# A change to a kernel

A Trainium2 kernel in raw Bass. Each change is traced through the code before it is run; then its result is given, and at the end why.

## The inputs

From the reference program:

~~~python
D_MODEL = 1024
BATCH = 1
SEQ = 256
DEPTH = 2
N_MIXERS = 2
N_A_LAYERS = (DEPTH + 1) // 2
N_B_LAYERS = DEPTH // 2
ATT_HEADS = 16
ATT_KV_HEADS = 4
HEAD_DIM = D_MODEL // ATT_HEADS
GROUP = ATT_HEADS // ATT_KV_HEADS
IDX_HEADS = 8
IDX_DIM = 64
TOPK_MAX = 256
Q_BLOCK = 128
ROPE_THETA = 10000.0
Q_COLS = ATT_HEADS * HEAD_DIM
KV_COLS = ATT_KV_HEADS * HEAD_DIM
IQ_COLS = IDX_HEADS * IDX_DIM
IK_COLS = IDX_DIM
IW_COLS = IDX_HEADS
IN_COLS = Q_COLS + 2 * KV_COLS + IQ_COLS + IK_COLS + IW_COLS
RWKV_HEAD = 64
RWKV_HEADS = D_MODEL // RWKV_HEAD
DECAY_LORA = 64
ICL_LORA = 64
GATE_LORA = 160
LNX_EPS = 64e-5
D_FF = 4 * D_MODEL
NORM_EPS = 1e-6
N_MIXERS_2 = 4
CONV_WIDTH = 3
CONV_DIM = D_MODEL
DIL_WINDOWS = (128, 512, 2048)
DIL_RATES = (1, 4, 16)
DIL_HEADS = 8
DIL_HEAD_DIM = D_MODEL // DIL_HEADS
DIL_DIM = DIL_HEADS * DIL_HEAD_DIM
SWA_HALF = 128
SWA_Q_HEADS = 16
SWA_KV_HEADS = 4
SWA_HEAD_DIM = 64
SWA_DIM = SWA_Q_HEADS * SWA_HEAD_DIM
DIFF_HEADS = 8
def setup_inputs(seed=0):
    out = dict(first_inputs(seed))
    for name, value in second_inputs(seed + 1).items():
        if name != "x":
            out[name + "_2"] = value
    return out
def setup_inputs(seed=0):
    import zlib
    import numpy as np
    out = dict(_drawn_inputs(seed))
    spreads = {}
    factors = {'rwkv_w1': 8.0,
     'rwkv_w2': 8.0,
     'rwkv_a0': 3.184,
     'rwkv_a1': 3.501,
     'rwkv_a2': 3.645,
     'rwkv_k_k': 4.519,
     'rwkv_k_a': 4.311,
     'rwkv_r_k': 3.441,
     'rwkv_lnx_w': 7.426,
     'rwkv_lnx_b': 7.47,
     'norm_g_2': 5.55,
     'final_g_2': 2.829}
    for name, (base, spread) in spreads.items():
        noise = np.random.default_rng([zlib.crc32(name.encode()), seed]).standard_normal(out[name].shape)
        drawn = base * np.exp(spread * noise) if base else spread * noise
        out[name] = __import__('jax').numpy.asarray(drawn.astype(out[name].dtype))
    for name, factor in factors.items():
        out[name] = (out[name] * factor).astype(out[name].dtype)
    return out
~~~

## The kernel

This version passes the check below. Parts that the changes do not touch are left out, as marked.

~~~python
from contextlib import ExitStack
import numpy as np
import concourse.bass as bass
from concourse import mybir
F32 = mybir.dt.float32
F32R = mybir.dt.float32r
BF16 = mybir.dt.bfloat16
ACT = mybir.ActivationFunctionType
ALU = mybir.AluOpType
AX = mybir.AxisListType
P = 128
SEQ = 256
TILES = SEQ // P
D = 1024
KT = D // P
# ... lines 16 to 41 left out
RN = 64
PAIRS = D // P
CHUNK = 64
CHUNKS = SEQ // CHUNK
DECAY_SCALE = -float(np.exp(-0.5))
LNX_EPS = 64e-5
LORA, GLORA = 64, 160
# ... lines 49 to 105 left out
def program(nc, A, out):
    parts, parts_bf = shape_constants()
    with ExitStack() as keep:
        def sem(name):
            return keep.enter_context(nc.semaphore(name))
# ... lines 111 to 128 left out
        X = sb("X", [P, TILES, D])
# ... lines 130 to 140 left out
        half_neg = sb("half_neg", [P, 2])
        less_k_a = sb("less_k_a", [P, KT])
        per_head = sb("per_head", [P, SEQ])
        view, at = {}, 0
# ... lines 145 to 148 left out
        at = 0
# ... lines 150 to 164 left out
        def xn_plan(t):
            t("xn_under", [P, 3 * KT * SEQ])
            return t("xn", [P, TILES, D])
        xn = scope(xn_plan)
        def mixer_plan(t):
            g2 = t("g2", [GHALF, 2, D])
            t("act_hi0_lo0_under", [P, 2 * KT * SEQ])
            return dict(g2=g2, vT=t("vT", [P, PAIRS, SEQ]), a=t("a", [P, PAIRS, SEQ]))
        mixer = scope(mixer_plan)
# ... lines 174 to 179 left out
        def dsa_plan(t):
            return dict(
# ... lines 182 to 190 left out
                rden=t("rden", [P, 2, GROUP]), o=t("o_dsa", [P, TILES, D]),
                w_idx=t("w_idx", [P, KT, 2 * HD + IDX_HEADS]),
            )
        def mlp_plan(t):
            return dict(relu=t("ff_relu", [P, 2, BLOCK]), sq=t("ff_sq", [P, 2, BLOCK]),
                        mod_w=t("mod_w", [P, 3, D]),
                        mod_all=t("mod_all", [P, 3 * D]),
                        hi=t("ff_hi", [P, 2, 4, SEQ], F32R), lo=t("ff_lo", [P, 2, 4, SEQ], F32R))
        def rwkv_plan(t):
            over = dict(rr=t("rr", [P, PAIRS, SEQ]), k=t("k_r", [P, PAIRS, SEQ]), bk=t("bk", [P, PAIRS, CHUNKS, 2, CHUNK]),
                        uv=t("uv", [P, PAIRS, CHUNKS, 2, RN]), gmid=t("gmid", [GHALF, 2, SEQ]), pc=t("pc", [P, PAIRS, CHUNKS]),
                        v_mean=t("v_mean", [P, PAIRS, CHUNKS]))
            flat = over["bk"][:, :, :, :, :].rearrange("p a c s t -> p (a c s t)")
            over["ka"] = flat[:, 2 * D:4 * D].rearrange("p (a t) -> p a t", t=SEQ)
            over["raw_kk"] = flat[:, 0:2 * D].rearrange("p (a t) -> p a t", t=SEQ)
            over["kk_square"] = over["ka"]
            free = over["uv"][:, :, :, :, :].rearrange("p a c s t -> p (a c s t)")
            over["f_w"], over["f_a"] = (free[:, 2 * D * n:2 * D * (n + 1)].rearrange("p (k t) -> p k t", t=SEQ) for n in range(2))
            over["y"], over["g"] = over["bk"][:, :, :, 0, :], over["bk"][:, :, :, 1, :]
# ... lines 210 to 217 stand in the diff
            return over
        def conv_plan(t):
            return dict(xin=t("xin", [P, 4, SEQ]), t=t("tpad", [P, 4, SEQ + 2]), cv=t("cv", [P, 4, SEQ]),
                        sz=t("sz", [P, 4, SEQ]), y=t("y_conv", [P, 4, SEQ]),
                        tmp=t("gated_conv", [P, 2, BLOCK]))
        def dil_plan(t):
            return dict(qk=t("qk", [P, 2 * DIL_GROUPS * DIL_HEADS, SEQ]), v=t("v_dil", [P, TILES, D]),
                        z=t("z_dil", [P, TILES, D]), xs=t("xs_d", [P, 2, BLOCK]), rot=t("rot_d", [P, 2, BLOCK]))
# ... lines 226 to 230 left out
        S = scope(dsa_plan)
        M = scope(mlp_plan)
        R = scope(rwkv_plan)
        MIXED = (act_f, R["f_w"], R["f_a"], R["rr"], act_f, act_f)
        less = mixer["vT"]
# ... lines 236 to 269 left out
        mod_full, mod_ready = sem("mod_full"), sem("mod_ready")
        up_relu, up_sq, mid_hi, mid_lo = sem("up_relu"), sem("up_sq"), sem("mid_hi"), sem("mid_lo")
# ... lines 272 to 278 stand in the diff
        k_early = sem("k_early")
        lora2_full, lora2_ready, ka_ready, k_ready = (sem(n) for n in ("lora2_full", "lora2_ready", "ka_ready", "k_ready"))
        cum_ready, cum_less, exp_step, decay_ready = (sem(n) for n in ("cum_ready", "cum_less", "exp_step", "decay_ready"))
        v_means, v_step, vT_full, vT_ready, v_centred = (sem(n) for n in ("v_means", "v_step", "vT_full", "vT_ready", "v_centred"))
        glora_full, glora_ready, gain_ready = sem("glora_full"), sem("glora_ready"), sem("gain_ready")
        less_ready = sem("less_k_a_ready")
        b_ready, b_late, operands, operands_late = sem("b_ready"), sem("b_late"), sem("scan_operands"), sem("scan_operands_late")
# ... lines 286 to 311 left out
        HALVES = (slice(0, BLOCK), slice(BLOCK, D))
# ... lines 313 to 318 left out
        def number(base, k, it, turn=8):
            return base + k if it is None else it * turn + (base + k)
        @block.sync
        def _(sp):
            def load(base, k, src, it=None, turn=8):
# ... lines 324 to 327 left out
                if len(src.shape) == 3:
                    dst = dst.rearrange("p (k n) -> p k n", k=src.shape[1])
                sp.dma_start(dst, src).then_inc(loaded[slot], 16)
# ... lines 331 to 392 left out
        def _(pool):
            def root(n, i):
                pool.wait_ge(sums_full, TILES * n + i + 1)
                pool.tensor_tensor(rstd[:, i:i + 1], total[:, i:i + 1], half_neg[:, i:i + 1], ALU.pow).then_inc(rstd_ready, 1)
# ... lines 397 to 399 left out
            def mid_root():
                pool.wait_ge(mid_total, 2)
                pool.tensor_tensor(mid_rstd, mid_sum, half_neg[:, :], ALU.pow).then_inc(mid_rooted, 1)
# ... lines 403 to 426 left out
            def load_lora():
                pool.wait_ge(x_updated, 4)
                pool.memset(R["hT"][:, :, 0:1], 0.0).then_inc(hT_edge, 1)
                for name in ("w1", "a1", "g1"):
                    pool.dma_start(R[name][:], A[f"rwkv_{name}"][0].rearrange("(k p) n -> p k n", p=P)).then_inc(lora_loaded, 16)
                for name, rows in (("w2", slice(0, LORA)), ("a2", slice(LORA, P))):
                    pool.dma_start(R["w2a2"][rows, :], A[f"rwkv_{name}"][0]).then_inc(lora_loaded, 16)
            def load_g2():
                pool.wait_ge(lora_full, 2)
                g2 = A["rwkv_g2"][0]
                pool.dma_start(mixer["g2"][:, :, :], g2.rearrange("(m p) n -> p m n", p=GHALF)).then_inc(g2_loaded, 16)
            halves = (slice(0, RN), slice(RN, P))
            def centre_values(half):
                at = slice(4 * half, 4 * half + 4)
                for h, rows in enumerate((slice(RN, P), slice(0, RN))):
                    v = R["uv"][rows, at, :, h, :].rearrange("p a c n -> p (a c) n")
                    mean = R["v_mean"][rows, at, :].rearrange("p a c -> p (a c)").unsqueeze(2).broadcast_to([RN, 4 * CHUNKS, RN])
                    pool.tensor_tensor(v, v, mean, ALU.add).then_inc(v_centred, 1)
                pool.wait_ge(v_centred, 2 * half + 2)
            def bonus_products(half):
                at = slice(4 * half, 4 * half + 4)
                for h, rows in enumerate(halves):
                    pool.tensor_tensor(R["k"][rows, at, :].rearrange("p a (c t) -> p (a c) t", t=CHUNK),
                                       R["rr"][rows, at, :].rearrange("p a (c t) -> p (a c) t", t=CHUNK),
                                       R["bk"][rows, at, :, 1 - h, :].rearrange("p a c t -> p (a c) t"), ALU.mult).then_inc(bonus_step, 1)
# ... lines 452 to 457 left out
            def late_operands():
                at = slice(4, 8)
                pool.tensor_tensor(R["kk"][:, at, :], R["kk"][:, at, :], R["sg"][:, at, :], ALU.mult)
                pool.tensor_tensor(R["rr"][:, at, :], R["rr"][:, at, :], R["cum"][:, at, :], ALU.mult).then_inc(late_step, 1)
                pool.wait_ge(late_step, 1)
                for h, rows in enumerate(halves):
                    for slot, src in ((h, mixer["a"]), (1 - h, R["k"])):
                        pool.tensor_tensor(R["bk"][rows, at, :, slot, :].rearrange("p a c t -> p (a c) t"),
                                                  src[rows, at, :].rearrange("p a (c t) -> p (a c) t", t=CHUNK),
                                           R["pinv"][rows, at, :].rearrange("p a (c t) -> p (a c) t", t=CHUNK), ALU.mult).then_inc(operands_late, 1)
# ... lines 468 to 475 stand in the diff
                pool.tensor_tensor(R["k"][:, at, :], R["k"][:, at, :], R["ka"][:, at, :], ALU.mult).then_inc(k_ready, 1)
# ... lines 477 to 483 stand in the diff
                weigh_bonus(0)
                pool.wait_ge(decay_ready, 2)
# ... lines 486 to 491 stand in the diff
                pool.wait_ge(glora_ready, 4)
                for pair in range(PAIRS):
                    gained = pool.tensor_scalar(mixer["a"][:, pair, :], glora[:, pair, :], LNX_W[:, pair:pair + 1], None, ALU.mult)
                gained.then_inc(gain_ready, 1)
                for b, u in ((0, 0), (2, 0), (1, 1), (3, 1)):
                    at = slice(2 * b, 2 * b + 2)
                    pool.wait_ge(bonus_taken, 2 * u + b // 2 + 1)
                    for pair in (2 * b, 2 * b + 1):
                        moved = pool.tensor_scalar(mixer["vT"][:, pair, :], mixer["vT"][:, pair, :], LNX_B[:, pair:pair + 1], None, ALU.add)
                    moved.then_inc(late_step, 1)
                    pool.wait_ge(late_step, 2 + 2 * u + b // 2)
                    pool.tensor_tensor(mixer["vT"][:, at, :], mixer["vT"][:, at, :], glora[:, at, :], ALU.mult).then_inc(offset_ready, 1)
                pool.wait_ge(gain_ready, 1)
                for c in range(CHUNKS):
# ... lines 506 to 510 left out
                    pool.tensor_tensor(R["pinv"][:, :, c * CHUNK:(c + 1) * CHUNK], R["y"][:, :, c, :],
                                       mixer["a"][:, :, c * CHUNK:(c + 1) * CHUNK], ALU.mult).then_inc(y_gained, 1)
# ... lines 513 to 516 left out
            pool.memset(half_neg[:, :], -0.5).then_inc(half_ready, 1)
# ... lines 518 to 531 left out
        def _(act):
# ... lines 533 to 547 left out
            def square(src, junk, to, sem_, count):
                act.wait_ge(sem_, count)
                act.activation(junk, src, ACT.Square, scale=D ** -0.5, accum_out=to).then_inc(squared, 1)
# ... lines 551 to 582 left out
            def late_loads():
# ... lines 584 to 587 left out
                for l in range(2):
                    act.dma_start(gate[:, l, :], A["b_mod_2"][l, 2 * D:3 * D].partition_broadcast(P)).then_inc(gate_loaded, 16)
# ... lines 590 to 712 left out
            def rwkv_in():
# ... lines 714 to 718 left out
                def leave(n):
                    act.wait_ge(granule_used, base + PER_BLOCK * (n + 1))
                    c, half = n // 2, n % 2
                    for j in range(2):
                        src = bank[2 * half + j][:, :]
                        if c < 2:
                            at = 4 * half + 2 * j
                            dst, src = R["k" if c == 0 else "rr"][:, at:at + 2, :], src.rearrange("p (k t) -> p k t", k=2)
                            act.activation(dst, src, ACT.Copy).then_inc(rkv_copied, 1)
# ... lines 728 to 740 left out
                for b in range(4):
                    act.wait_ge(turned, 4 * 3 + b + 1)
                    for kk in range(2):
                        kt = 2 * b + kk
                        moved = act.activation(R["hT"][:, kt, 1:SEQ + 1], bank[RKV_TURN[b]][:, kk * SEQ:(kk + 1) * SEQ], ACT.Copy, scale=MIXER[1][:, kt:kt + 1])
# ... lines 746 to 749 left out
                def splits(first, last):
                    for k in range(first, last):
                        split_hi(base, k)
                def keep_a(half):
                    act.wait_ge(less_ready, 1)
                    act.wait_ge(kk_sums, 1)
                    act.wait_ge(lora2_ready, 4 * half + 4)
                    for pair in range(4 * half, 4 * half + 4):
                        kept = act.activation(R["ka"][:, pair, :], mixer["a"][:, pair, :], ACT.Identity, bias=less_k_a[:, pair:pair + 1], scale=K_A[:, pair:pair + 1])
                    kept.then_inc(ka_ready, 1)
                def open_gates(half):
                    for pair in range(4 * half, 4 * half + 4):
                        act.wait_ge(lora2_full, 2 * (pair // 2) + 2)
                        src = slice(pair % 2 * SEQ, (pair % 2 + 1) * SEQ)
                        for j, (bias, dst) in enumerate(((W0, less), (A0, mixer["a"]))):
                            sg = act.activation(dst[:, pair, :], bank[4 + 2 * (pair % 4 // 2) + j][:, src], ACT.Sigmoid, bias=bias[:, pair:pair + 1])
                        sg.then_inc(lora2_ready, 1)
                splits(4, 8)
                leave(0)
                splits(8, 11)
                round_mix(1, (0, 1))
                splits(11, 12)
# ... lines 772 to 774 left out
                act.activation(R["mid"][0:LORA, :], bank[4][0:LORA, 0:SEQ], ACT.Tanh).then_inc(mid_ready, 1)
                act.activation(R["mid"][LORA:P, :], bank[4][LORA:P, 0:SEQ], ACT.Copy).then_inc(mid_ready, 1)
                splits(12, 13)
                round_mix(2, (0, 1))
                splits(13, 14)
                round_mix(2, (2, 3))
                splits(14, 16)
                leave(2)
                splits(16, 18)
                act.wait_ge(kk_made, 1)
                act.activation(R["kk_square"], R["raw_kk"], ACT.Square).then_inc(kk_squared, 1)
                splits(18, 20)
# ... lines 787 to 799 stand in the diff
                at = slice(4 * half, 4 * half + 4)
                act.wait_ge(cum_less, half + 1)
                act.activation(R["sg"][:, at, :], less[:, at, :], ACT.Exp, scale=DECAY_SCALE)
                act.activation(R["pinv"][:, at, :], R["cum"][:, at, :], ACT.Exp, scale=-DECAY_SCALE).then_inc(exp_step, 1)
                act.wait_ge(exp_step, 2 * half + 1)
                act.activation(R["cum"][:, at, :], R["cum"][:, at, :], ACT.Exp, scale=DECAY_SCALE).then_inc(exp_step, 1)
                act.wait_ge(exp_step, 2 * half + 2)
                act.activation(R["pc"][:, at, :], R["cum"][:, at, :].rearrange("p a (c t) -> p a c t", c=CHUNKS)[:, :, :, CHUNK - 1], ACT.Copy).then_inc(decay_ready, 1)
            def root(count):
                act.wait_ge(sums_ready, count)
                act.activation(per_head[:, :], per_head[:, :], ACT.Sqrt).then_inc(rw_root, 1)
            def rwkv_mid():
                for b in range(4):
                    act.wait_ge(glora_full, b + 1)
                    act.activation(glora[:, 2 * b:2 * b + 2, :], bank[b][:, :].rearrange("p (k t) -> p k t", k=2), ACT.Copy).then_inc(glora_ready, 1)
            def copy_values():
                for b in range(4):
                    act.wait_ge(vT_full, b + 1)
                    act.activation(mixer["vT"][:, 2 * b:2 * b + 2, :], bank[4 + b][:, :].rearrange("p (k t) -> p k t", k=2), ACT.Copy).then_inc(vT_ready, 1)
# ... lines 819 to 1012 left out
        def _(dve):
# ... lines 1014 to 1034 left out
            def scale_turned(n, b, dst, g, ready, shift=None, banks=(4, 5, 6, 7)):
                dve.wait_ge(turned, 4 * n + b + 1)
                for kk in range(2):
                    kt = 2 * b + kk
                    src = bank[banks[b]][:, kk * SEQ:(kk + 1) * SEQ]
# ... lines 1040 to 1081 left out
            def add_tile(name, n, i, l=None, tmp=None):
# ... lines 1083 to 1087 left out
                to, src = X[:, i, at], bank[2 * n + i][:, :]
                if l is not None:
# ... lines 1090 to 1092 left out
                    dve.tensor_tensor(tmp[:, i, :], src, gate[:, l, at], ALU.mult).then_inc(x_step, 1)
                    dve.wait_ge(x_step, step + 1)
                    src = tmp[:, i, :]
                dve.tensor_tensor(to, to, src, ALU.add).then_inc(x_updated, 1)
# ... lines 1097 to 1104 left out
            def dsa():
# ... lines 1106 to 1182 left out
                def output(u):
# ... lines 1184 to 1186 left out
                    dve.tensor_tensor(S["o"][:, i, n * SEQ:(n + 1) * SEQ].rearrange("p (c d) -> p c d", c=GROUP),
                                      bank[6 + slot][:, 0:GROUP * HD].rearrange("p (c d) -> p c d", c=GROUP),
                                      S["rden"][:, slot, :].unsqueeze(2).broadcast_to([P, GROUP, HD]), ALU.mult).then_inc(o_ready, 1)
# ... lines 1190 to 1282 left out
            def gate_rows(l, banks=(5, 3)):
                dve.wait_ge(gate_loaded, 32)
                for n, b in enumerate(banks):
# ... lines 1286 to 1291 stand in the diff
                dve.wait_ge(hT_edge, 1)
                def mix_part(pos, *parts):
# ... lines 1294 to 1304 left out
                def splits(first, last):
                    for k in range(first, last):
                        split_lo(base, k)
                def sum_decays(half):
                    at = slice(4 * half, 4 * half + 4)
                    for pair in range(4 * half, 4 * half + 4):
                        dve.wait_ge(lora2_ready, pair + 1)
                        sc = dve.tensor_tensor_scan(R["cum"][:, pair, :], view["keep"], less[:, pair, :], 0.0, ALU.mult, ALU.add)
                    sc.then_inc(cum_ready, 1)
                    dve.wait_ge(cum_ready, half + 1)
                    dve.tensor_tensor(less[:, at, :], R["cum"][:, at, :], less[:, at, :], ALU.subtract).then_inc(cum_less, 1)
# ... lines 1316 to 1327 left out
                splits(4, 6)
                mix_part(1, 0, 1)
                splits(6, 7)
                mix_part(1, 2, 3)
                splits(7, 8)
                mix_part(2, 0, 1, 2, 3)
                mix_part(3, 0, 1)
                splits(8, 9)
# ... lines 1336 to 1338 left out
                splits(9, 10)
                mix_part(3, 3)
                rest_part(1, 2, 3)
                splits(10, 11)
                dve.wait_ge(mix_lo, 4)
                mix_part(4, 0, 1)
                splits(11, 12)
                mix_part(4, 2, 3)
                splits(12, 13)
                rest_part(2, 0, 1, 2, 3)
                splits(13, 14)
                dve.wait_ge(rkv_copied, 4)
                dve.tensor_tensor(R["raw_kk"], R["k"][:, :, :], K_K.unsqueeze(2).broadcast_to([P, PAIRS, SEQ]), ALU.mult).then_inc(kk_made, 1)
                splits(14, 15)
                dve.wait_ge(mix_lo, 12)
                mix_part(5, 0, 1)
                splits(15, 16)
                mix_part(5, 2, 3)
# ... lines 1357 to 1369 stand in the diff
                at = slice(4 * half, 4 * half + 4)
                for h, rows in enumerate((slice(RN, P), slice(0, RN))):
                    dve.tensor_reduce(R["v_mean"][rows, at, :].rearrange("p a c -> p (a c)"),
                                      R["uv"][rows, at, :, h, :].rearrange("p a c n -> p (a c) n"), AX.X, ALU.add).then_inc(v_step, 1)
                dve.wait_ge(v_step, 2 * half + 2)
                dve.tensor_scalar(R["v_mean"][:, at, :], R["v_mean"][:, at, :], -1.0 / RN, None, ALU.mult).then_inc(v_means, 2)
# ... lines 1376 to 1394 stand in the diff
                def pairs_of(b):
# ... lines 1396 to 1417 stand in the diff
                    def done(u, name):
                        dve.wait_ge(sc_dve[u], at_dve(it, name))
# ... lines 1420 to 1423 left out
                    for u in range(2):
# ... lines 1425 to 1428 left out
                        dve.transpose(m.rearrange("p j t -> p (j t)"), n.rearrange("p j t -> p (j t)")).then_inc(sc_dve[u], 1)
                        for w in range(2):
# ... lines 1431 to 1436 stand in the diff
                        product(u, "keys")
                        dve.tensor_tensor(scan[u]["keys"][:, :, :], tiles(4 * u), all_tiles(key_mask), ALU.mult).then_inc(sc_dve[u], 1)
# ... lines 1439 to 1449 left out
                    if it == SCAN_TURNS - 1:
                        for u in range(2):
                            for half in range(2):
# ... lines 1453 to 1455 left out
                                dve.tensor_tensor(mixer["vT"][:, at, :], mixer["vT"][:, at, :], bank[4 * u + 2 + half][:, :].rearrange("p (k t) -> p k t", k=2), ALU.mult).then_inc(bonus_taken, 1)
# ... lines 1457 to 1467 left out
                    for u in range(2):
                        product(u, "solved")
                        pair = 4 * it + 2 * u + 1
                        for h, rows in enumerate(halves):
# ... lines 1472 to 1474 left out
                    for u in range(2):
# ... lines 1476 to 1478 left out
                        r = R["rr"][:, at, CHUNK:SEQ]
                        dve.tensor_tensor(r, r, bank[4 * u + 1][:, 0:6 * CHUNK].rearrange("p (a t) -> p a t", a=2), ALU.add).then_inc(sc_dve[u], 1)
                        product(u, "flow")
                        dve.tensor_tensor(R["kk"][:, at, CHUNK:3 * CHUNK].rearrange("p a (c t) -> p a c t", c=2),
                                          bank[4 * u + 2][:, 0:4 * CHUNK].rearrange("p (a c t) -> p a c t", a=2, c=2),
                                          unit.unsqueeze(1).unsqueeze(1).broadcast_to([P, 2, 2, RN]), ALU.add).then_inc(sc_dve[u], 1)
                        dve.tensor_tensor(R["g"][:, at, 0:3, :], bank[4 * u + 3][:, 0:6 * CHUNK].rearrange("p (a c t) -> p a c t", a=2, c=3),
                                          R["pc"][:, at, 0:3].unsqueeze(3).broadcast_to([P, 2, 3, RN]), ALU.mult).then_inc(sc_dve[u], 1)
            def rwkv_out():
# ... lines 1488 to 1497 left out
                for c in range(1, CHUNKS - 1):
                    dve.wait_ge(chain_full, c)
                    st = state[:, c - 1, :, :]
                    dve.tensor_tensor(st, rows(c - 1), R["pc"][:, :, c:c + 1].broadcast_to([P, PAIRS, RN]), ALU.mult).then_inc(chain_scaled, 1)
# ... lines 1502 to 1507 left out
                dve.wait_ge(var_full, 2)
                dve.tensor_scalar(per_head[:, :], bank[4][:, 0:SEQ], 1.0 / RN, LNX_EPS, ALU.mult, ALU.add).then_inc(sums_ready, 1)
# ... lines 1510 to 1516 stand in the diff
                    dve.wait_ge(mix_hi, 12 + b + 1)
                    dve.tensor_tensor(act_lo[0][at], act_f[at], act_hi[0][at].bitcast(F32), ALU.subtract).then_inc(mix_lo, 1)
                dve.wait_ge(y_gained, CHUNKS)
                for b in range(4):
                    at = slice(2 * b, 2 * b + 2)
                    dve.wait_ge(spread_full, 1)
                    dve.tensor_tensor(act_f[:, at, :], R["pinv"][:, at, :], bank[4 + b][:, :].rearrange("p (k t) -> p k t", k=2), ALU.mult).then_inc(out_step, 1)
                    dve.wait_ge(out_step, b + 1)
                    dve.tensor_tensor(act_f[:, at, :], act_f[:, at, :], mixer["vT"][:, at, :], ALU.add).then_inc(mixed, 1)
# ... lines 1526 to 1658 left out
                dve.wait_ge(rstd_ready, TILES * 4 + i + 1)
                for cols in HALVES:
                    dve.scalar_tensor_tensor(xn[:, i, cols], X[:, i, cols], rstd[:, i:i + 1], scale_row[:, cols], ALU.mult, ALU.mult).then_inc(out_ready, 1)
# ... lines 1662 to 1668 stand in the diff
            conv()
            dilated()
        @block.tensor
        def _(pe):
            def token_tile(i, slot, hi, lo, kts, n, dst, first, last):
                for kk, kt in enumerate(kts):
                    at = slice(kk * n, (kk + 1) * n)
                    x_hi, x_lo = hi[:, kt, i * P:(i + 1) * P], lo[:, kt, i * P:(i + 1) * P]
                    begin, end = first and kk == 0, last and kk == len(kts) - 1
# ... lines 1678 to 1686 left out
            def feature_granule(g, slot, hi, lo, q, banks, groups=range(4), inc=True):
                if inc:
                    pe.wait_ge(lo_ready, g + 1)
                for f in groups:
                    dst = banks[f // 2][:, (f % 2) * SEQ:(f % 2 + 1) * SEQ]
                    for kk in range(2):
                        kt = 2 * q + kk
                        at = slice(kk * BLOCK + f * P, kk * BLOCK + (f + 1) * P)
                        begin = q == 0 and kk == 0 and f % 2 == 0
                        end = q == PER_BLOCK - 1 and kk == 1
# ... lines 1697 to 1709 left out
            def turn(n, src):
                for i in range(TILES):
                    for b in range(4):
                        for kk in range(2):
                            kt = 2 * b + kk
                            mm = pe.transpose(bank[4 + b][:, (kk * TILES + i) * P:(kk * TILES + i + 1) * P],
                                              src[:, i, kt * P:(kt + 1) * P], ident)
# ... lines 1717 to 1934 left out
            def rwkv_in():
# ... lines 1936 to 1940 left out
                def lora_decay_and_rate():
                    pe.wait_ge(mod_ready, 4)
                    pe.wait_ge(mixed, 12)
                    for kt in range(KT):
                        for m, rows in enumerate((slice(0, LORA), slice(LORA, P))):
                            mm = pe.matmul(bank[4][rows, 0:SEQ], R[("w1", "a1")[m]][:, kt, :], MIXED[1 + m][:, kt, :],
# ... lines 1947 to 1956 left out
                def second_lora(half):
                    if half == 0:
                        pe.wait_ge(mid_ready, 2)
                    else:
                        pe.wait_ge(lora2_ready, 4)
                    for pair in range(4 * half, 4 * half + 4):
                        for j, rows in enumerate((slice(0, LORA), slice(LORA, P))):
                            mm = pe.matmul(bank[4 + 2 * (pair % 4 // 2) + j][:, pair % 2 * SEQ:(pair % 2 + 1) * SEQ], R["w2a2"][rows, pair * P:(pair + 1) * P],
                                           R["mid"][rows, :], start=True, stop=True)
                        mm.then_inc(lora2_full, 1)
                pe.wait_ge(lora_loaded, 16 * 5)
                for n in range(6):
# ... lines 1969 to 1974 left out
                    if n == 4:
                        pe.wait_ge(mid_ready, 3)
                        pe.wait_ge(sums_ready, 1)
                    for q in range(PER_BLOCK):
# ... lines 1979 to 1981 left out
                        if c < 2:
                            feature_granule(g, g % RING, hi, lo, q, banks)
# ... lines 1984 to 1989 stand in the diff
                        lora_gate()
                        pe.wait_ge(kk_squared, 1)
# ... lines 1992 to 1997 stand in the diff
                for par in range(2):
                    for g in range(4):
                        mm = pe.matmul(bank[b][32 * g:32 * g + 32, at], head_of[:, par, :], values[:, 2 * g + par, at], start=par == 0, stop=par == 1)
                return mm
            def spread(first):
                for par in range(2):
                    for g in range(4):
                        group = slice(32 * g, 32 * g + 32)
# ... lines 2006 to 2014 stand in the diff
                    for j in range(2):
                        at, dst = slice((2 * b + j) * P, (2 * b + j + 1) * P), bank[b][:, j * SEQ:(j + 1) * SEQ]
                        for m in range(2):
                            mm = pe.matmul(dst, mixer["g2"][:, m, at], R["gmid"][:, m, :], start=m == 0, stop=m == 1)
                    mm.then_inc(glora_full, 1)
            def turn_values():
                for b in range(4):
                    pe.wait_ge(kk_ready, b + 1)
                    for j in range(2):
                        for c in range(CHUNKS):
                            for h, rows in enumerate(halves):
                                values = halves[1 - h]
# ... lines 2027 to 2029 left out
            def scan_loop():
                tiles = [(p, c, h) for p in range(2) for c in range(CHUNKS) for h in range(2)]
                for it in range(SCAN_TURNS):
# ... lines 2033 to 2036 left out
                    def kk(u, p, c, h):
                        return R["kk"][halves[h], 4 * it + 2 * u + p, c * CHUNK:(c + 1) * CHUNK]
                    def bk(u, p, c, h, slot):
                        return R["bk"][halves[h], 4 * it + 2 * u + p, c, slot, :]
                    def tile(u, name, p, c, h):
                        return scan[u][name][halves[h], 4 * p + c, :]
                    def each(u, b, left, right):
                        for p, c, h in tiles:
                            at = (4 * p + c) * CHUNK
                            mm = pe.matmul(bank[4 * u + b][halves[h], at:at + CHUNK], left(u, p, c, h), right(u, p, c, h), start=True, stop=True)
# ... lines 2047 to 2053 left out
                    def B(u, p, c, h):
                        return bk(u, p, c, h, h)
                    for u in range(2):
                        if it == 0:
                            pe.wait_ge(operands, u + 1)
# ... lines 2059 to 2143 left out
                    for u in range(2):
                        def both(p, c, h):
                            return R["uv"][:, 4 * it + 2 * u + p, c, h, :]
                        def keys(p, c, h):
                            return scan[u]["tok"][:, 4 * p + c, h * RN:(h + 1) * RN]
                        def removed(p, c, h):
                            return scan[u]["keys"][halves[h], 4 * p + c, :]
                        def put(b, n, h, left, right):
                            return pe.matmul(bank[4 * u + b][halves[h], n * CHUNK:(n + 1) * CHUNK], left, right, start=True, stop=True)
# ... lines 2153 to 2163 left out
                        for p, c, h in tiles:
                            if c:
                                mm = put(1, 3 * p + c - 1, h, removed(p, c, h), scan[u]["reads"][halves[h], 4 * p + c, h, :])
                        mm.then_inc(sc_pe[u], 1)
                        for p, c, h in tiles:
                            if 1 <= c < CHUNKS - 1:
                                mm = put(2, 2 * p + c - 1, h, removed(p, c, h), keys(p, c, h)[halves[h], :])
                        mm.then_inc(sc_pe[u], 1)
            def rwkv_out():
                def chunk_products(b, left, right):
                    for pair in range(PAIRS):
                        for at in halves:
                            mm = pe.matmul(bank[b][at, pair * RN:(pair + 1) * RN], left(at, pair), right(at, pair), start=True, stop=True)
# ... lines 2177 to 2184 left out
                for c in range(1, CHUNKS):
                    if c > 1:
                        pe.wait_ge(chain_ready, c - 1)
                    if c < CHUNKS - 1:
                        chunk_products(c - 1, chunk(R["kk"], c), states(c)).then_inc(chain_full, 1)
                    if c > 2:
                        pe.wait_ge(y_ready, c - 2)
                    chunk_products(2 + c % 2, states(c), chunk(R["rr"], c)).then_inc(y_full, 1)
# ... lines 2193 to 2199 stand in the diff
                    for q in range(PER_BLOCK):
                        if n == 0:
                            pe.wait_ge(mix_lo, 12 + q + 1)
# ... lines 2203 to 2207 left out
            def conv():
# ... lines 2209 to 2212 left out
                for half in range(2):
                    for n, (left, count) in enumerate(((conv_x, 1), (conv_t, 1), (conv_b, 1), (conv_z, 2))):
# ... lines 2215 to 2320 left out
~~~

## The check

Each version is built for the chip and then run in the instruction-level simulator with its race detector on. The run must end, and the outputs must be finite and agree with the reference within bounds. A version can fail by a data race, a semaphore race, a deadlock, NaN or inf, wrong values, a read of memory that it has not written, or a refusal by the build. The simulator fills memory that was never written with NaN and refuses most reads of bytes that still belong to an earlier tile.

## Change 1, to the kernel above

~~~diff
--- before.py
+++ after.py
@@ -210,8 +210,10 @@
             with ExitStack() as s:
                 t2 = room(s)
                 over.update(hT=t2("hT", [P, KT, SEQ + 1]), xx=t2("xx", [P, KT, SEQ]),
-                            w1=t2("w1", [P, KT, LORA]), a1=t2("a1", [P, KT, LORA]), w2a2=t2("w2a2", [P, D]),
+                            w1=t2("w1", [P, KT, LORA]), a1=t2("a1", [P, KT, LORA]),
                             mid=t2("mid", [P, SEQ]), g1=t2("g1", [P, KT, GLORA]))
+                t2("w2a2_under", [P, 7 * D - KT * (2 * SEQ + 1 + 2 * LORA + GLORA) - SEQ])
+                over["w2a2"] = t2("w2a2", [P, D])
             for n in ("kk", "pinv", "cum", "sg"):
                 over[n] = t(n, [P, PAIRS, SEQ])
             over["state"] = over["cum"][:, 0:4, :].rearrange("p a t -> p (a t)").rearrange("p (s a n) -> p s a n", s=2, a=PAIRS)
@@ -272,7 +274,6 @@
         ff_opened = sem("ff_opened")
         hT_edge, shifted, mixed, mix_hi, mix_lo = (sem(n) for n in ("hT_edge", "shifted", "mixed", "mix_hi", "mix_lo"))
         hT_ready, rkv_copied, lora_full, mid_ready = (sem(n) for n in ("hT_ready", "rkv_copied", "lora_full", "mid_ready"))
-        kk_inverse = sem("kk_inverse")
         kk_made, kk_squared, kk_sums, kk_spread, kk_ready = (sem(n) for n in ("kk_made", "kk_squared", "kk_sums", "kk_spread", "kk_ready"))
         sums_ready, rw_root, rw_inverse = sem("head_sums_ready"), sem("head_roots"), sem("head_inverses")
         square_step = sem("square_rstd_step")
@@ -468,8 +469,6 @@
             def rwkv():
                 at = slice(4, 8)
                 load_g2()
-                pool.wait_ge(sums_ready, 1)
-                pool.tensor_tensor(per_head[:, :], per_head[:, :], half_neg[:, 0:1].broadcast_to([P, SEQ]), ALU.pow).then_inc(kk_inverse, 1)
                 pool.wait_ge(operands, 2)
                 pool.wait_ge(ka_ready, 2)
                 pool.wait_ge(kk_made, 1)
@@ -477,7 +476,7 @@
                 pool.wait_ge(kk_ready, 4)
                 pool.tensor_tensor(mixer["a"][:, at, :], mixer["a"][:, at, :], R["kk"][:, at, :], ALU.mult).then_inc(b_late, 1)
                 pool.wait_ge(b_late, 1)
-                pool.wait_ge(v_means, 4)
+                pool.wait_ge(v_means, 2)
                 pool.wait_ge(vT_full, 4)
                 centre_values(0)
                 bonus_products(0)
@@ -486,6 +485,7 @@
                 pool.wait_ge(k_ready, 1)
                 late_operands()
                 pool.wait_ge(operands_late, 4)
+                pool.wait_ge(v_means, 4)
                 centre_values(1)
                 bonus_products(1)
                 weigh_bonus(1)
@@ -787,13 +787,15 @@
                 leave(3)
                 act.wait_ge(lora_full, 2)
                 act.activation(R["gmid"][:, :, :], bank[0][0:GHALF, :].rearrange("p (m t) -> p m t", m=2), ACT.Sigmoid).then_inc(mid_ready, 1)
+                root(1)
                 open_gates(0)
                 keep_a(0)
-                splits(20, 24)
+                splits(20, 21)
+                decays(0)
+                splits(21, 24)
                 leave(4)
                 open_gates(1)
                 keep_a(1)
-                decays(0)
                 leave(5)
                 decays(1)
             def decays(half):
@@ -1286,6 +1288,7 @@
                     dve.wait_ge(mod_full, 4 * l + 3 + n)
                     to = gate[:, l, n * BLOCK:(n + 1) * BLOCK]
                     dve.tensor_tensor(to, to, bank[b][:, :], ALU.add).then_inc(mod_ready, 1)
+            halves = (slice(0, RN), slice(RN, P))
             def rwkv_in():
                 base = STREAM["rkv"]
                 hT, xx = R["hT"], R["xx"]
@@ -1357,13 +1360,26 @@
                 splits(16, 20)
                 dve.wait_ge(kk_sums, 1)
                 dve.tensor_scalar(per_head[:, :], bank[1][:, 0:SEQ], 1e-24, None, ALU.max).then_inc(sums_ready, 1)
+                invert(1)
                 sum_decays(0)
-                splits(20, 22)
+                splits(20, 21)
+                for b in range(4):
+                    final_kk(b)
+                dve.wait_ge(kk_ready, 2)
+                at = slice(0, 4)
+                dve.tensor_tensor(mixer["a"][:, at, :], mixer["a"][:, at, :], R["kk"][:, at, :], ALU.mult).then_inc(b_ready, 1)
+                splits(21, 22)
                 dve.wait_ge(ka_ready, 1)
-                at = slice(0, 4)
                 dve.tensor_tensor(R["k"][:, at, :], R["k"][:, at, :], R["ka"][:, at, :], ALU.mult).then_inc(k_early, 1)
                 splits(22, 24)
+                dve.wait_ge(decay_ready, 1)
+                dve.wait_ge(b_ready, 1)
+                dve.wait_ge(k_early, 1)
+                dve.wait_ge(kk_ready, 4)
+                early_operands(0)
+                dve.wait_ge(lora2_full, 8)
                 sum_decays(1)
+                early_operands(1)
                 means(0)
             def means(half):
                 dve.wait_ge(rkv_copied, 10 + 2 * half)
@@ -1376,19 +1392,19 @@
             def invert(n):
                 dve.wait_ge(rw_root, n)
                 dve.reciprocal(per_head[:, :], per_head[:, :]).then_inc(rw_inverse, 1)
-            halves = (slice(0, RN), slice(RN, P))
+            def early_operands(u):
+                at = slice(2 * u, 2 * u + 2)
+                for h, rows in enumerate(halves):
+                    for slot, src in ((h, mixer["a"]), (1 - h, R["k"])):
+                        dve.tensor_tensor(R["bk"][rows, at, :, slot, :].rearrange("p a c t -> p (a c) t"),
+                                          src[rows, at, :].rearrange("p a (c t) -> p (a c) t", t=CHUNK),
+                                          R["pinv"][rows, at, :].rearrange("p a (c t) -> p (a c) t", t=CHUNK), ALU.mult)
+                dve.tensor_tensor(R["kk"][:, at, :], R["kk"][:, at, :], R["sg"][:, at, :], ALU.mult)
+                dve.tensor_tensor(R["rr"][:, at, :], R["rr"][:, at, :], R["cum"][:, at, :], ALU.mult).then_inc(operands, 1)
             def final_kk(b):
                 at = slice(2 * b, 2 * b + 2)
                 dve.wait_ge(kk_spread, 1)
                 dve.tensor_tensor(R["kk"][:, at, :], R["raw_kk"][:, at, :], bank[4 + b][:, :].rearrange("p (k t) -> p k t", k=2), ALU.mult).then_inc(kk_ready, 1)
-            def rwkv_mid():
-                at = slice(0, 4)
-                final_kk(0)
-                final_kk(1)
-                dve.wait_ge(kk_ready, 2)
-                dve.tensor_tensor(mixer["a"][:, at, :], mixer["a"][:, at, :], R["kk"][:, at, :], ALU.mult).then_inc(b_ready, 1)
-                final_kk(2)
-                final_kk(3)
             def scan_loop():
                 def tiles(b, n=8):
                     return bank[b][:, 0:n * CHUNK].rearrange("p (j t) -> p j t", t=CHUNK)
@@ -1396,22 +1412,6 @@
                     return bank[b][:, :].rearrange("p (c s t) -> p c s t", c=CHUNKS, s=2)
                 def all_tiles(mask):
                     return mask.unsqueeze(1).broadcast_to([P, 8, CHUNK])
-                def early_operands(u):
-                    at = slice(2 * u, 2 * u + 2)
-                    for h, rows in enumerate(halves):
-                        for slot, src in ((h, mixer["a"]), (1 - h, R["k"])):
-                            dve.tensor_tensor(R["bk"][rows, at, :, slot, :].rearrange("p a c t -> p (a c) t"),
-                                              src[rows, at, :].rearrange("p a (c t) -> p (a c) t", t=CHUNK),
-                                              R["pinv"][rows, at, :].rearrange("p a (c t) -> p (a c) t", t=CHUNK), ALU.mult)
-                    dve.tensor_tensor(R["kk"][:, at, :], R["kk"][:, at, :], R["sg"][:, at, :], ALU.mult)
-                    dve.tensor_tensor(R["rr"][:, at, :], R["rr"][:, at, :], R["cum"][:, at, :], ALU.mult).then_inc(operands, 1)
-                dve.wait_ge(decay_ready, 1)
-                dve.wait_ge(b_ready, 1)
-                dve.wait_ge(k_early, 1)
-                dve.wait_ge(kk_ready, 4)
-                for u in range(2):
-                    early_operands(u)
-                means(1)
                 for it in range(SCAN_TURNS):
                     def product(u, name):
                         dve.wait_ge(sc_pe[u], at_pe(it, name))
@@ -1431,6 +1431,8 @@
                             cut = dve.tensor_tensor(scan[u]["cross"][:, w, :, :], tiles(4 * u), all_tiles(cross_mask[:, w, :]), ALU.mult)
                         cut.then_inc(sc_dve[u], 1)
                         dve.tensor_tensor(q, n, all_tiles(unit), ALU.add).then_inc(sc_dve[u], 1)
+                    if it == 0:
+                        means(1)
                     for u in range(2):
                         product(u, "square")
                         dve.transpose(scan[u]["m"][:, :, :].rearrange("p j t -> p (j t)"), bank[4 * u + 1][:, :]).then_inc(sc_dve[u], 1)
@@ -1510,7 +1512,7 @@
                 dve.wait_ge(offset_ready, 4)
                 dve.wait_ge(gain_ready, 1)
                 split_lo(STREAM["rwkv_out"], 2)
-                invert(1)
+                invert(2)
                 split_lo(STREAM["rwkv_out"], 3)
                 def rest_out(b):
                     at = (slice(None), slice(2 * b, 2 * b + 2), slice(None))
@@ -1662,7 +1664,6 @@
             dsa()
             mlp(0, "rkv")
             rwkv_in()
-            rwkv_mid()
             scan_loop()
             rwkv_out()
             mlp(1, "conv")
@@ -1984,6 +1985,10 @@
                         else:
                             token_granule(g, g % RING, hi, lo, (2 * q, 2 * q + 1), BLOCK, (banks[0][:, :], banks[1][:, :]),
                                           q == 0, q == PER_BLOCK - 1)
+                        if n == 4 and q == 1:
+                            pe.wait_ge(rw_inverse, 1)
+                            pe.wait_ge(lora2_ready, 4)
+                            spread(4).then_inc(kk_spread, 1)
                     if n == 1:
                         lora_decay_and_rate()
                     if n == 3:
@@ -1992,6 +1997,7 @@
                         head_sums(1, R["kk_square"]).then_inc(kk_sums, 1)
                         second_lora(0)
                     if n == 4:
+                        pe.wait_ge(kk_ready, 4)
                         second_lora(1)
             halves = (slice(0, RN), slice(RN, P))
             def head_sums(b, values, at=slice(0, SEQ)):
@@ -2006,9 +2012,6 @@
                         mm = pe.matmul(bank[first + g][:, par * SEQ:(par + 1) * SEQ], rows_of[group, par, :], per_head[group, :], start=True, stop=True)
                 return mm
             def rwkv_mid():
-                pe.wait_ge(kk_inverse, 1)
-                pe.wait_ge(lora2_ready, 8)
-                spread(4).then_inc(kk_spread, 1)
                 pe.wait_ge(g2_loaded, 16)
                 for b in range(4):
                     pe.wait_ge(rkv_copied, 10 + 2 * (b // 2))
@@ -2193,7 +2196,7 @@
                 for half in range(2):
                     pe.wait_ge(y_sq, 2 * half + 2)
                     head_sums(4, R["sg"], slice(half * P, (half + 1) * P)).then_inc(var_full, 1)
-                pe.wait_ge(rw_inverse, 1)
+                pe.wait_ge(rw_inverse, 2)
                 spread(4).then_inc(spread_full, 1)
                 pe.wait_ge(y_ready, CHUNKS - 1)
                 for n in range(2):
~~~

### Trace

1. Hunks in order.
- R plan: `w2a2` moves behind `w2a2_under`; `mid` and `g1` slide down.
- `kk_inverse` and Pool's `pow` on `per_head` go; Pool waits `v_means` 2, then 4.
- ACT: `root(1)` added, `decays(0)` moved between `splits(20, 21)` and `splits(21, 24)`.
- DVE: `halves` hoisted; `invert(1)`, `final_kk`, the `b_ready` product and `early_operands` move into `rwkv_in`; `means(1)` moves into turn 0 of the scan; `rwkv_mid` goes; `invert(2)` later.
- PE: `spread(4)` after granule q=1 of n=4, `kk_ready` 4 before `second_lora(1)`, `rw_inverse` 2 later; `rwkv_mid` loses three lines.

2. Offsets inside the overlay, in fp32 columns. hT 0–2056, xx 2056–4104, w1 4104–4616, a1 4616–5128, mid 5128–5384, g1 5384–6664. The pad is 7168 − 8·801 − 256 = 504, so w2a2 is 7168–8192. The late names: kk 0–2048, pinv 2048–4096, cum 4096–6144, sg 6144–8192. The overlay still ends at 8192, so space does not grow.

3. Does the early half destroy live operands? `decays(0)` writes sg pairs 0–3, 6144–7168, which stops where w2a2 begins. It touches g1's tail, but ACT passed `act.wait_ge(lora_full, 2)`. cum pairs 0–3 end at 5120, below mid at 5128. w1 and a1 were consumed before `mid_ready`, hence before any `lora2_ready`. pinv pairs 0–3 cover hT's tail and part of xx; the printed `mix_part(5, ...)` calls precede `sum_decays(0)` on DVE, and ACT waits `cum_less`.

4. The second half: `sum_decays(1)` writes 5120–6144, over mid, which `second_lora(1)` reads. Its own wait for pair 4 is only `lora2_ready` 5. The new `dve.wait_ge(lora2_full, 8)` covers it: four increments per half, the eighth from the last pair. `decays(1)` then overwrites w2a2 after `cum_less` 2, also later than those matmuls.

5. New w2a2 bytes 7688–8192 at load time: R's earlier names sum to 2048+2048+4096+4096+512+32+32 = 12864 columns, and M totals 12288. If the scopes share a base, as the plan suggests, M lies below. The load waits `x_updated` 4; S's full layout is left out.

6. `per_head` chain. DVE's `max` raises `sums_ready`; ACT `root(1)` waits 1, takes Sqrt and raises `rw_root`; DVE `invert(1)` waits that and raises `rw_inverse`; PE waits 1. Sqrt then reciprocal equals the old power −0.5, with 1e-24 giving a finite 1e12. The Trainium skill's ScalarE page recommends this pair over Rsqrt. The later round needs `rw_root` 2 and `rw_inverse` 2, which both changed lines have. The later `root` call is left out; the second `sums_ready` increment makes its count 2.

7. Can this deadlock? PE n=4 needs `sums_ready` 1 and `mid_ready` 3; the old code needed both as well, so the ring holds at least four granules, since `splits(16, 20)` precedes `sums_ready`. PE runs granules 16 and 17, then waits `rw_inverse` 1 and `lora2_ready` 4. ACT supplies root and `open_gates(0)` before `splits(20, 21)`. That split needs at most granule 16 free, already issued. DVE: `sum_decays(0)`, split 20, then `final_kk` on `kk_spread`; nothing PE needs for it comes later. ACT `decays(0)` needs `cum_less` 1, before split 20 on DVE. Granules 18 and 19 then free slots for 22 and 23. PE waits `kk_ready` 4, which DVE raises before split 21. DVE's `decay_ready` 1 is met by ACT before its split 21. `lora2_full` 8 follows `kk_ready` 4. `open_gates(1)` follows `leave(4)` at granule 20. No cycle appears.

8. Does the moved product race with `keep_a(0)`? DVE writes `mixer["a"]` pairs 0–3 before `dve.wait_ge(ka_ready, 1)`, while ACT's `keep_a(0)` reads them. `kk_spread` only proves `lora2_ready` 4, raised ahead of `keep_a(0)`. However DVE first runs `splits(20, 21)`, and ACT issues `split_hi` of 20 after `keep_a(0)`. A low part is the value minus the high part (the printed activation form subtracts `act_hi`), so `split_lo` has to wait for `split_hi`. The PSUM page has the ScalarE queue as strict FIFO, so that high part comes after the reads. The body of `split_lo` is left out, but its operand requires the edge.

9. Banks 4–7. `second_lora(0)` fills them, ACT drains by `lora2_ready` 4, `spread(4)` rewrites, DVE drains by `kk_ready` 4, `second_lora(1)` rewrites, ACT drains in `open_gates(1)`. Next is `turn_values`, whose `kk_ready` waits are now stale, and PE's `lora2_ready` 8 is removed. The gap is tested at `pe.wait_ge(rkv_copied, 10 + 2 * (b // 2))`: for b=2 it is 12, met only by `leave(5)`, which ACT issues after `open_gates(1)`. The four blocks of `leave` before it give 8, `leave(4)` gives 10. So the drain is ordered. The spread lies inside n=4's accumulation, which uses banks 0 and 1, so its `start=True` clears other banks only.

10. `bk` aliases. raw_kk is bk pairs 0–3, ka is pairs 4–7. `early_operands` writes pairs 0–3 after `kk_ready` 4, when every raw_kk read is over. `keep_a(1)` may still write ka, in pairs 6–7. The DVE reads of a, k, kk, pinv, sg and cum come after `b_ready`, `k_early`, `kk_ready` and `decay_ready` waits. Row slices start all SBUF operands in one quadrant.

11. Does earlier `operands` release the scan too soon? The old increment did not imply the glora or vT copies, since ACT makes them after its `rwkv_in`; other waits, left out, must cover them. Pool's late k and a products still wait `operands` 2, `ka_ready` 2 and `kk_ready` 4, with b's late product disjoint from pairs 0–3.

12. `means(1)`: `rkv_copied` 12, `v_step` 4, `v_means` to 4. Pool centres pairs 0–3 at 2 and pairs 4–7 at 4; DVE reads pairs 4–7 only. DVE reaches it after the first scan products, with no need of Pool's `v_means` 4 step printed before it.

13. Python names: `root`, `decays`, `invert`, `final_kk` and `spread` are defined before the calls execute, and `halves` before use.

14. The riskiest access is the product over `mixer["a"]` against `keep_a(0)`, closed by `splits(20, 21)` on both engines. Next is `turn_values`, closed by `rkv_copied` 12. No fault is found; the forecast is a pass, with left-out split and scan waits as the remaining doubt.

Verdict before the run: it passes the check (chance of passing: 80 in 100).

### Result

The version passed the check.

## Why change 1 passed

A near version failed with a data race:

~~~text
RaceCondition: Single-core race (core 0)
READ(mid) without proper synchronization with prior op WRITE(sg) which is Activation instruction #336, but this READ is only synchronized with Activation instructions through #335.
Prior Instruction I-1341 : ACT Activation wait:S[cum_less]>=1 out=[dt.float32@sg_set:[[2048, 128], [1, 1024]]] in=[dt.float32@vT_set:[[2048, 128], [1, 1024]], 0, -0.6065306597126334, 0] func=ActivationFunctionType.Exp 
[cut]
~~~

From that version to this one:

~~~diff
--- before.py
+++ after.py
@@ -211,6 +211,8 @@
                 t2 = room(s)
                 over.update(hT=t2("hT", [P, KT, SEQ + 1]), xx=t2("xx", [P, KT, SEQ]),
-                            w1=t2("w1", [P, KT, LORA]), a1=t2("a1", [P, KT, LORA]), w2a2=t2("w2a2", [P, D]),
+                            w1=t2("w1", [P, KT, LORA]), a1=t2("a1", [P, KT, LORA]),
                             mid=t2("mid", [P, SEQ]), g1=t2("g1", [P, KT, GLORA]))
+                t2("w2a2_under", [P, 7 * D - KT * (2 * SEQ + 1 + 2 * LORA + GLORA) - SEQ])
+                over["w2a2"] = t2("w2a2", [P, D])
             for n in ("kk", "pinv", "cum", "sg"):
                 over[n] = t(n, [P, PAIRS, SEQ])
@@ -1376,4 +1378,5 @@
                 dve.wait_ge(kk_ready, 4)
                 early_operands(0)
+                dve.wait_ge(lora2_full, 8)
                 sum_decays(1)
                 early_operands(1)
~~~

The weakest place is `R["mid"]` under the moved `decays(0)`. In the starting kernel `decays(0)` followed `open_gates(1)`, whose last `lora2_full` wait is 8, so every `second_lora` read of `mid` was over. Change 1 puts it ahead of `open_gates(1)` on ACT, so that wait no longer stands between the reads of `second_lora(1)` and this write.

In the near version `w2a2` stood before `mid`: `w2a2` at 5128–6152, `mid` at 6152–6408. The first half of `sg` is 6144–7168 and covers `mid`. The message names exactly this: `WRITE(sg)` by the ACT Exp with 1024 columns against `READ(mid)`.

Moving `w2a2` to 7168–8192 puts `mid` at 5128–5384. The first half of `cum` ends at 5120 and the first half of `sg` stops at 7168, so both operands of `second_lora(1)` survive. Now `sum_decays(1)` writes 5120–6144 over `mid`. Its pair 4 waits `lora2_ready` 5, which shows only `lora2_full` 6. `dve.wait_ge(lora2_full, 8)` covers the matmuls of pairs 6 and 7; no run of the new layout without that wait is shown.

The rule, from the message and the layout code: aliased names still need an order between the last read and the overwrite.

On a chip. No chip run of this version is shown, and a pass in the simulator leaves that open.

The trace in hindsight. The forecast was right. Steps 3 and 4 decided it, with offsets that recount correctly.

Step 2 is false where it says "The overlay still ends at 8192": the old overlay ended at 2056 + 2048 + 512 + 512 + 1024 + 256 + 1280 = 7688. Its conclusion stands, since `sg` already ended at 8192.

Step 8 rests on the left-out `split_lo` body, step 5 on S's layout, step 11 on unseen scan waits, and step 9 on the unprinted place of the `turn_values` call. The pass shows no race reported there in this run. The trace did not test the earlier `final_kk` writes of `kk`, 0–2048, over `hT`; the pass reports no fault there either.

To carry over. When a write is moved ahead of a matmul in a scope whose buffers overlay each other, recompute the column ranges of every operand still to be read. After relocating an operand, check which later write now covers it and which wait proves its last read.
